# Moving the gelu-block shuffle DMAs from the sync queue to the gpsimd queue

A Trainium2 kernel in raw Bass, reviewed for correctness before it was run.

## The reference

~~~python
import jax
import jax.numpy as jnp
from jax import lax
import numpy as np
D_MODEL = 2048
BATCH = 1
SEQ = 256
DEPTH = 2
MIX_WIDTH = D_MODEL
MLSTM_WIDTH = MIX_WIDTH // 2
MLSTM_HEADS = 4
MLSTM_DV = MLSTM_WIDTH // MLSTM_HEADS
MLSTM_DK = MLSTM_DV // 2
MLSTM_CHUNK = 64
POOL_WIDTH = MIX_WIDTH - MLSTM_WIDTH
POOL_WINDOWS = (2, 4, 8, 16)
POOL_GROUP = POOL_WIDTH // len(POOL_WINDOWS)
EVEN_SIZES = (MLSTM_HEADS * MLSTM_DK, MLSTM_HEADS * MLSTM_DK, MLSTM_WIDTH, MLSTM_WIDTH, MLSTM_HEADS, MLSTM_HEADS, POOL_WIDTH)
EVEN_IN = sum(EVEN_SIZES)
GLA_HEADS = 4
GLA_DK_TOTAL = D_MODEL // 2
GLA_DV_TOTAL = D_MODEL
GLA_DK = GLA_DK_TOTAL // GLA_HEADS
GLA_DV = GLA_DV_TOTAL // GLA_HEADS
GLA_GATE_RANK = 16
GLA_TAU = 16.0
GLA_CHUNK = 32
ODD_SIZES = (GLA_DK_TOTAL, GLA_DK_TOTAL, GLA_DV_TOTAL, GLA_DV_TOTAL, GLA_GATE_RANK)
ODD_IN = sum(ODD_SIZES)
PEER_KEYS = 128
PEER_EXPERTS = PEER_KEYS * PEER_KEYS
PEER_HEADS = 8
PEER_QDIM = 256
PEER_HALF = PEER_QDIM // 2
PEER_TOPK = 16
PEER_BLOCK = 128
N_EVEN = (DEPTH + 1) // 2
N_ODD = DEPTH // 2
EPS = 1e-6
kernel_name = 'hybrid_mlstm_pool_gla_peer'
def _split(z, sizes):
    return jnp.split(z, np.cumsum(sizes)[:-1].tolist(), axis=-1)
def rmsnorm(x, g):
    xf = x.astype(jnp.float32)
    y = xf * lax.rsqrt(jnp.mean(xf * xf, axis=-1, keepdims=True) + EPS)
    return (y * g.astype(jnp.float32)).astype(x.dtype)
def headnorm(x, g):
    H, d = x.shape[-2:]
    y = x * lax.rsqrt(jnp.mean(x * x, axis=-1, keepdims=True) + EPS)
    return y * g.astype(jnp.float32).reshape(H, d)
def _to_chunks(a, L):
    nc = a.shape[2] // L
    a = a.reshape(a.shape[:2] + (nc, L) + a.shape[3:])
    return jnp.moveaxis(a, 2, 0)
def _from_chunks(a):
    a = jnp.moveaxis(a, 0, 2)
    return a.reshape(a.shape[:2] + (a.shape[2] * a.shape[3],) + a.shape[4:])
def mlstm_chunkwise(q, k, v, i_pre, f_pre):
    f32 = jnp.float32
    B, H, S, DK = q.shape
    DV = v.shape[-1]
    L = MLSTM_CHUNK
    q = q.astype(f32)
    k = k.astype(f32) * (DK ** -0.5)
    v = v.astype(f32)
    ig = i_pre.astype(f32)
    lf = jax.nn.log_sigmoid(f_pre.astype(f32))
    causal = jnp.tril(jnp.ones((L, L), dtype=bool))
    def step(carry, inp):
        C, n, m = carry
        q_, k_, v_, i_, f_ = inp
        b = jnp.cumsum(f_, axis=-1)
        dmat = jnp.where(causal, b[..., :, None] - b[..., None, :] + i_[..., None, :], -jnp.inf)
        inter = b + m[..., None]
        m_t = jnp.maximum(jnp.max(dmat, axis=-1), inter)
        a_inter = jnp.exp(inter - m_t)
        s = jnp.einsum('bhtd,bhsd->bhts', q_, k_) * jnp.exp(dmat - m_t[..., None])
        num = jnp.einsum('bhts,bhsv->bhtv', s, v_) + a_inter[..., None] * jnp.einsum('bhvd,bhtd->bhtv', C, q_)
        den = jnp.sum(s, axis=-1) + a_inter * jnp.einsum('bhd,bhtd->bht', n, q_)
        h = num / jnp.maximum(jnp.abs(den), jnp.exp(-m_t))[..., None]
        bL = b[..., -1]
        dec = bL[..., None] - b + i_
        m_new = jnp.maximum(bL + m, jnp.max(dec, axis=-1))
        wk = jnp.exp(dec - m_new[..., None])
        sc = jnp.exp(bL + m - m_new)
        C_new = sc[..., None, None] * C + jnp.einsum('bhs,bhsv,bhsd->bhvd', wk, v_, k_)
        n_new = sc[..., None] * n + jnp.einsum('bhs,bhsd->bhd', wk, k_)
        return (C_new, n_new, m_new), h
    init = (jnp.zeros((B, H, DV, DK), f32), jnp.zeros((B, H, DK), f32), jnp.zeros((B, H), f32))
    xs = (_to_chunks(q, L), _to_chunks(k, L), _to_chunks(v, L), _to_chunks(ig, L), _to_chunks(lf, L))
    _, h = lax.scan(step, init, xs)
    return _from_chunks(h)
def multiscale_pool(p, w_pool, pool_scale):
    f32 = jnp.float32
    S = p.shape[1]
    pf = p.astype(f32)
    cs = jnp.pad(jnp.cumsum(pf, axis=1), ((0, 0), (1, 0), (0, 0)))
    t = jnp.arange(S)
    outs = []
    for g, w in enumerate(POOL_WINDOWS):
        sl = slice(g * POOL_GROUP, (g + 1) * POOL_GROUP)
        c = cs[..., sl]
        lo = jnp.maximum(t + 1 - w, 0)
        cnt = jnp.minimum(t + 1, w).astype(f32)
        mixed = (c[:, 1:] - c[:, lo]) / cnt[:, None] - pf[..., sl]
        outs.append(jnp.einsum('bsc,cd->bsd', mixed, w_pool[g].astype(f32)))
    y = jnp.concatenate(outs, axis=-1) * pool_scale.astype(f32)
    return y.astype(p.dtype)
def gla_chunkwise(q, k, v, log_a):
    f32 = jnp.float32
    B, H, S, DK = q.shape
    DV = v.shape[-1]
    L = GLA_CHUNK
    q = q.astype(f32) * (DK ** -0.5)
    k = k.astype(f32)
    v = v.astype(f32)
    la = log_a.astype(f32)
    causal = jnp.tril(jnp.ones((L, L), dtype=bool))
    def step(St, inp):
        q_, k_, v_, a_ = inp
        b = jnp.cumsum(a_, axis=-2)
        rel = jnp.where(causal[..., None], b[..., :, None, :] - b[..., None, :, :], -jnp.inf)
        att = jnp.einsum('bhtd,bhsd,bhtsd->bhts', q_, k_, jnp.exp(rel))
        o = jnp.einsum('bhts,bhsv->bhtv', att, v_) + jnp.einsum('bhtd,bhdv->bhtv', q_ * jnp.exp(b), St)
        bL = b[..., -1:, :]
        S_new = jnp.exp(bL[..., 0, :])[..., None] * St + jnp.einsum('bhsd,bhsv->bhdv', k_ * jnp.exp(bL - b), v_)
        return S_new, o
    xs = (_to_chunks(q, L), _to_chunks(k, L), _to_chunks(v, L), _to_chunks(la, L))
    _, o = lax.scan(step, jnp.zeros((B, H, DK, DV), f32), xs)
    return _from_chunks(o)
def even_mixer(h, w_in, b_igate, b_fgate, head_gain, w_pool, pool_scale, w_out):
    B, S, _ = h.shape
    H = MLSTM_HEADS
    z = h @ w_in
    q, k, v, o, ig, fg, p = _split(z, EVEN_SIZES)
    def heads(a, d):
        return a.reshape(B, S, H, d).transpose(0, 2, 1, 3)
    hm = mlstm_chunkwise(heads(q, MLSTM_DK), heads(k, MLSTM_DK), heads(v, MLSTM_DV),
                         (ig + b_igate).transpose(0, 2, 1), (fg + b_fgate).transpose(0, 2, 1))
    hm = headnorm(hm.transpose(0, 2, 1, 3), head_gain).reshape(B, S, MLSTM_WIDTH)
    hm = hm * jax.nn.sigmoid(o.astype(jnp.float32))
    hp = multiscale_pool(p, w_pool, pool_scale)
    y = jnp.concatenate([hm.astype(h.dtype), hp], axis=-1)
    return y @ w_out
def odd_mixer(h, w_in, w_gate, b_gate, head_gain, w_out):
    B, S, _ = h.shape
    H = GLA_HEADS
    z = h @ w_in
    q, k, v, r, gl = _split(z, ODD_SIZES)
    log_a = jax.nn.log_sigmoid((gl @ w_gate + b_gate).astype(jnp.float32)) / GLA_TAU
    def heads(a, d):
        return a.reshape(B, S, H, d).transpose(0, 2, 1, 3)
    o = gla_chunkwise(heads(q, GLA_DK), heads(k, GLA_DK), heads(v, GLA_DV), heads(log_a, GLA_DK))
    o = headnorm(o.transpose(0, 2, 1, 3), head_gain).reshape(B, S, GLA_DV_TOTAL)
    y = (o * jax.nn.silu(r.astype(jnp.float32))).astype(h.dtype)
    return y @ w_out
def peer_ffn(h, w_q, sub_keys, u_tab, v_tab):
    f32 = jnp.float32
    B, S, D = h.shape
    hb = h.reshape((B * S) // PEER_BLOCK, PEER_BLOCK, D)
    keys = sub_keys.astype(f32)
    def block(xb):
        T = xb.shape[0]
        q = (xb @ w_q).reshape(T, PEER_HEADS, 2, PEER_HALF).astype(f32)
        s = jnp.einsum('thpc,hpnc->thpn', q, keys)
        sv, si = lax.top_k(s, PEER_TOPK)
        cand = (sv[:, :, 0, :, None] + sv[:, :, 1, None, :]).reshape(T, PEER_HEADS, PEER_TOPK * PEER_TOPK)
        cv, ci = lax.top_k(cand, PEER_TOPK)
        e1 = jnp.take_along_axis(si[:, :, 0], ci // PEER_TOPK, axis=-1)
        e2 = jnp.take_along_axis(si[:, :, 1], ci % PEER_TOPK, axis=-1)
        eid = e1 * PEER_KEYS + e2
        g = jax.nn.softmax(cv, axis=-1)
        u = jnp.take(u_tab, eid, axis=0)
        a = jnp.einsum('td,thkd->thk', xb, u).astype(f32)
        coef = (g * jax.nn.gelu(a, approximate=False)).astype(xb.dtype)
        vv = jnp.take(v_tab, eid, axis=0)
        return jnp.einsum('thk,thkd->td', coef, vv)
    y = lax.map(block, hb)
    return y.reshape(B, S, D)
def setup_inputs(seed: int = 0) -> dict:
    key = jax.random.key(seed)
    ks = jax.random.split(key, 21)
    f32 = jnp.float32
    def nrm(k, shape, std):
        return jax.random.normal(k, shape, f32) * std
    def gain(k, shape):
        return 1.0 + 0.02 * jax.random.normal(k, shape, f32)
    return {
        'x': jax.random.normal(ks[0], (BATCH, SEQ, D_MODEL), f32),
        'e_norm': gain(ks[1], (N_EVEN, D_MODEL)),
        'e_w_in': nrm(ks[2], (N_EVEN, D_MODEL, EVEN_IN), D_MODEL ** -0.5),
        'e_b_igate': nrm(ks[3], (N_EVEN, MLSTM_HEADS), 0.1),
        'e_b_fgate': 3.0 + nrm(ks[4], (N_EVEN, MLSTM_HEADS), 0.5),
        'e_head_gain': gain(ks[5], (N_EVEN, MLSTM_WIDTH)),
        'e_w_pool': nrm(ks[6], (N_EVEN, len(POOL_WINDOWS), POOL_GROUP, POOL_GROUP), POOL_GROUP ** -0.5),
        'e_pool_scale': gain(ks[7], (N_EVEN, POOL_WIDTH)),
        'e_w_out': nrm(ks[8], (N_EVEN, MIX_WIDTH, D_MODEL), MIX_WIDTH ** -0.5),
        'o_norm': gain(ks[9], (N_ODD, D_MODEL)),
        'o_w_in': nrm(ks[10], (N_ODD, D_MODEL, ODD_IN), D_MODEL ** -0.5),
        'o_w_gate': nrm(ks[11], (N_ODD, GLA_GATE_RANK, GLA_DK_TOTAL), GLA_GATE_RANK ** -0.5),
        'o_b_gate': nrm(ks[12], (N_ODD, GLA_DK_TOTAL), 0.1),
        'o_head_gain': gain(ks[13], (N_ODD, GLA_DV_TOTAL)),
        'o_w_out': nrm(ks[14], (N_ODD, GLA_DV_TOTAL, D_MODEL), GLA_DV_TOTAL ** -0.5),
        'f_norm': gain(ks[15], (DEPTH, D_MODEL)),
        'f_w_q': nrm(ks[16], (DEPTH, D_MODEL, PEER_HEADS * PEER_QDIM), D_MODEL ** -0.5),
        'f_sub_keys': nrm(ks[17], (DEPTH, PEER_HEADS, 2, PEER_KEYS, PEER_HALF), PEER_HALF ** -0.5),
        'f_u': nrm(ks[18], (DEPTH, PEER_EXPERTS, D_MODEL), D_MODEL ** -0.5),
        'f_v': nrm(ks[19], (DEPTH, PEER_EXPERTS, D_MODEL), PEER_HEADS ** -0.5),
        'final_norm': gain(ks[20], (D_MODEL,)),
    }
def reference(x, e_norm, e_w_in, e_b_igate, e_b_fgate, e_head_gain, e_w_pool, e_pool_scale, e_w_out,
              o_norm, o_w_in, o_w_gate, o_b_gate, o_head_gain, o_w_out,
              f_norm, f_w_q, f_sub_keys, f_u, f_v, final_norm):
    for layer in range(DEPTH):
        j = layer // 2
        if layer % 2 == 0:
            x = x + even_mixer(rmsnorm(x, e_norm[j]), e_w_in[j], e_b_igate[j], e_b_fgate[j], e_head_gain[j],
                               e_w_pool[j], e_pool_scale[j], e_w_out[j])
        else:
            x = x + odd_mixer(rmsnorm(x, o_norm[j]), o_w_in[j], o_w_gate[j], o_b_gate[j], o_head_gain[j], o_w_out[j])
        x = x + peer_ffn(rmsnorm(x, f_norm[layer]), f_w_q[layer], f_sub_keys[layer], f_u[layer], f_v[layer])
    return rmsnorm(x, final_norm)
_drawn_inputs = setup_inputs
def setup_inputs(seed=0):
    import zlib
    import numpy as np
    out = dict(_drawn_inputs(seed))
    spreads = {}
    factors = {'e_b_igate': 200.0, 'o_head_gain': 28.488, 'final_norm': 23.652}
    for name, (base, spread) in spreads.items():
        noise = np.random.default_rng([zlib.crc32(name.encode()), seed]).standard_normal(out[name].shape)
        drawn = base * np.exp(spread * noise) if base else spread * noise
        out[name] = jnp.asarray(drawn.astype(out[name].dtype))
    for name, factor in factors.items():
        out[name] = (out[name] * factor).astype(out[name].dtype)
    return out
~~~

## The kernel before

This version passed the check below.

Parts that the change does not touch are left out, as marked.

~~~python
from contextlib import ExitStack
import concourse.bass as bass
import numpy as np
from concourse import mybir
F32 = mybir.dt.float32
F32R = mybir.dt.float32r
BF16 = mybir.dt.bfloat16
U32 = mybir.dt.uint32
ALU = mybir.AluOpType
ACT = mybir.ActivationFunctionType
AX = mybir.AxisListType
P = 128
D = 2048
T = 256
TB = T // P
KB = D // P
EPS = 1e-6
M_HEADS, M_DK, M_DV = 4, 128, 256
M_WIDTH = M_HEADS * M_DV
POOL_WINDOWS = (2, 4, 8, 16)
POOL_GROUP = 256
G_HEADS, G_DK, G_DV = 4, 256, 512
G_RANK = 16
G_TAU = 16.0
G_SUB = 16
N_KEYS = 128
HEADS = 8
TOPK = 16
ITEMS = TB * HEADS
U_TURNS = N_KEYS // 4
SC_FIRST = U_TURNS // 2
DIRECT = 4 * (SC_FIRST - 1)
SC_TOKENS = 16
SC_TURNS = T // SC_TOKENS
WPARTS = 2
PIECES = 8
PIECE = KB * T // PIECES
BACK = 16
BACK_PIECE = KB * T // BACK
GAIN_PIECES = 8
GAIN_FROM = 5
V_TURN = 8
SHUFFLED = SC_FIRST - 2
QUADS = P // 32
SLAB = 1024
RING = 4
HELD = 3
NEG = -1e30
PHASES = [("qk", 0, 16), ("v", 0, 16), ("p", 0, 16), ("o", 0, 16), ("out", 0, 32), ("wq", 0, 32),
# ... lines 50 to 61 left out
DENSE = [sum(k for n, l, k in PHASES if l == layer and n not in ("u", "vt")) for layer in range(2)]
XT, HT = 0, 4096
E_Q, E_K, E_V, E_SO = 8192, 9216, 10240, 12288
E_PAD, E_PW = 16, 16 + T
E_PT, E_S2, E_S4 = 14336, 16512, 18688
E_PE, E_MASK, E_WPOOL, E_ICNT, E_WG = 20864, 22400, 22912, 24960, 25984
E_ROWS, E_SEL = 26560, 28352
O_Q, O_K, O_V, O_R, O_B, O_KE, O_QE, O_ATT = 8192, 10240, 12288, 16384, 20480, 22528, 26624, 28672
O_KX, O_QX = O_KE + 2048, O_KE + 3072
O_WGATE, O_WGL, O_GLT = 26624, 27648, 27904
O_TRI = O_Q
ONES = (29376, O_TRI + T)
F_GAIN, F_SCALED, F_OUT = 8192, 10240, 12288
K_TURNED = DIRECT * T
K_QS, K_TK, K_SC, K_KEYS = 20480, 20992, 24576, 30720
def decoder_kernel(nc, x_in, dense0, dense1, u0, u1, v_tab, keys, gains, last_gain, gates_in, w_pool, inv_count,
                   w_glow, w_gate, out):
    ctx = ExitStack()
    with ctx:
        def sb(name, shape, dt=F32):
            return ctx.enter_context(nc.sbuf_tensor(name, shape, dt))
        def S(name):
            return ctx.enter_context(nc.semaphore(name))
        spill = nc.dram_tensor("x_spill", (P, TB * D), F32).ap()
        big = sb("big", [P, 32768])
        act_hi_t = sb("act_hi_t", [P, KB, T], F32R)
        act_lo_t = sb("act_lo_t", [P, KB, T], F32R)
# ... lines 89 to 117 left out
        ps = ctx.enter_context(nc.psum_tensor("ps", [P, 8, 512], F32))
# ... lines 119 to 200 left out
        s_upright = S("s_upright")
        s_shuffled = [S(f"s_shuffled{b}") for b in range(2)]
        s_mix = S("s_mix")
        s_part = S("s_part")
        s_sum = S("s_sum")
# ... lines 206 to 210 left out
        def at(o, n, k=None):
            a = big[:, o:o + n]
            return a if k is None else a.rearrange("p (k t) -> p k t", k=k)
        def pool_bank(j):
            return ps[:, (5, 6, 7, 2)[j // 2], T * (j % 2):T * (j % 2) + T]
        SCORES_AT, OUTPUTS_AT = (0, 1, 3, 5), (2, 4, 6, 7)
        V_BANKS = ((2, 7), (0, 1))
        O_BANK = 3
        def o_sum(h):
            return ps[:, 5 + h % 2, 0:T]
        GLA_AT = 1
        KE_BUFS = 4
        def ke_buf(g):
            return at(O_V + 1024 * (g % KE_BUFS), 1024, 8)
        G_PER = P // G_SUB
# ... lines 226 to 231 left out
        CROSS = T // G_SUB
# ... lines 233 to 237 left out
        G_NORM = [0, 16, 32, 48]
        G_EH, G_PS, G_OH, G_BG = 64, 72, 80, 96
        N_CONSTS = 5
        POOL_CONSTS = 15
        IDENT_CONSTS = 3
        WG_W = 36
        BY_HALF = [(tb, c) for tb in range(TB) for c in range(4)]
        BY_GROUP = [(tb, c) for c in range(4) for tb in range(TB)]
        BY_BANK = [(tb, c) for c in range(2) for tb in range(TB)] + [(tb, c) for tb in range(TB) for c in (2, 3)]
        ROWS = {0: BY_HALF, 1: BY_GROUP, 2: BY_BANK, 3: BY_GROUP, 4: BY_BANK}
        FIRST_DONE = {k: max(n for n in range(8) if ROWS[k][n][0] == 0) + 1 for k in range(5)}
        OUT_BANKS = {0: ((2, 7), (0, 3)), 1: ((2, 7), (0, 1))}
        def turned(j):
            b, o = j // 4 * 2, P * (j % 4)
            return ps[:, b:b + 2, o:o + P]
        turned_t = at(K_TURNED, 2048).rearrange("p (i b e) -> p i b e", i=2, b=TB)
        def whole_turn(turn):
            a = big[:, 1024 * turn:1024 * (turn + 1)] if isinstance(turn, int) else big[:, bass.ds(turn * 1024, 1024)]
            return a.rearrange("p (a b q f) -> p q b a f", a=QUADS, b=TB, q=4)
        def expert_block(i, q):
            return whole_turn(i * 2 + q // 4)[:, q % 4]
        def xs(tb, c):
            return at(XT + D * tb + 512 * c, 512)
        def rows_added(k, n):
            return 8 * (k - 1) + n
        CHUNKS = KB // 2
        def lin(turn, m, a):
            return turn * m + a if isinstance(turn, int) else turn[0] * (3 * m) + (turn[1] * m + a)
        def before(turn):
            return turn - 1 if isinstance(turn, int) else (turn[0], turn[1] - 1)
        def fixed(turn):
            return turn if isinstance(turn, int) else turn[1]
        def u_bank(turn, tb):
            return 4 + (2 * fixed(turn) + tb) % 3
        UPRIGHT = 7
        FILL = {("h", 0): 0, ("y", 0): 1, ("k", 0): 2, ("h", 1): 3, ("y", 1): 4, ("k", 1): 5}
        block = ctx.enter_context(nc.Block())
        @block.sync
        def _(sp):
            for c in range(4):
                sp.dma_start(at(XT + 1024 * c, 1024), x_in[:, c // 2, 1024 * (c % 2):1024 * (c % 2 + 1)]).then_inc(s_x[c], 16)
            sp.dma_start(gain[:, :], gains).then_inc(s_gain, 16)
            def load(slot, n, src, wait=True):
                if wait:
                    sp.wait_ge(s_used, n - (RING - 1))
                sp.dma_start(w_raw[:, slot, :], src).then_inc(s_landed[slot], 16)
            for layer, (dense, u) in enumerate(((dense0, u0), (dense1, u1))):
                n0 = SLAB0["qk", layer]
                if layer == 0:
                    for s in range(RING):
                        load(s, s, dense[s], wait=False)
                with sp.Fori(1 if layer == 0 else 0, DENSE[layer] // RING) as i:
                    for s in range(RING):
                        load(s, i * RING + (n0 + s), dense[bass.ds(i * RING + s, 1)].rearrange("a p n -> (a p) n"))
                n0 = SLAB0["u", layer]
                def u_load(i, s):
                    load(s % RING, i * 8 + (n0 + s), u[bass.ds(i * 8 + s, 1)].rearrange("a p n -> (a p) n"))
                def shuffle(j, b, a):
                    sp.wait_ge(s_mix, j * 2 + (2 * U_TURNS * layer + 2))
                    for q in range(QUADS):
                        dst = big[32 * q:32 * (q + 1), bass.ds(j * 1024 + 256 * a, 256)]
                        sp.dma_start(dst.rearrange("p (b x) -> p b x", b=TB),
                                     turned_t[32 * a:32 * (a + 1), b, :, P * q:P * (q + 1)]).then_inc(s_shuffled[b], 16)
                with sp.Fori(0, 2) as i:
                    for s in range(8):
                        u_load(i, s)
                with sp.Fori(0, SHUFFLED // 2) as j:
                    for b in range(2):
                        for s in range(8):
                            u_load(j * 2 + (2 + b), s)
                            if 3 <= s < 7:
                                shuffle(j * 2 + b, b, s - 3)
                with sp.Fori(SC_FIRST, U_TURNS) as i:
                    for s in range(8):
                        u_load(i, s)
                n0 = SLAB0["vt", layer]
                vrows = v_tab[layer].rearrange("(e p) (h n) -> e p h n", p=P, h=2)
                with sp.Fori(0, (N_KEYS - 4) // 2) as i:
                    for s in range(RING):
                        load(s, i * RING + (n0 + s),
                             vrows[bass.ds(i * 2 + s // 2, 1), :, s % 2, :].rearrange("a p n -> (a p) n"))
                for s in range(8):
                    load(s % RING, n0 + 2 * (N_KEYS - 4) + s,
                         vrows[N_KEYS - 4 + s % 4:N_KEYS - 3 + s % 4, :, s // 4, :].rearrange("a p n -> (a p) n"))
            for tb in range(TB):
                for c in range(4):
                    if (tb, c) in ((1, 0), (1, 1)):
                        sp.wait_ge(s_fin_act, c + 1)
                    else:
                        sp.wait_ge(s_fin, 4 * tb + c + 1 - 2 * tb)
                    sp.dma_start(out[:, tb, 512 * c:512 * (c + 1)], at(F_OUT + D * tb + 512 * c, 512)).then_inc(s_out, 16)
            sp.wait_ge(s_out, 128)
        @block.gpsimd
        def _(pool):
            count = [0]
            def step(ins):
                ins.then_inc(s_pool, 1)
                count[0] += 1
                pool.wait_ge(s_pool, count[0])
            step(pool.memset(epst[:, :], EPS))
            step(pool.memset(ident[:, :], 0.0))
            step(pool.affine_select(out=ident[:, :], in_=ident[:, :], compare_op=ALU.not_equal, fill=1.0,
                                    base=0, pattern=[[-1, P]], channel_multiplier=1))
            assert count[0] == IDENT_CONSTS, count[0]
            step(pool.memset(at(ONES[0], P), 1.0))
            step(pool.memset(at(E_WG, 16 * WG_W), 0.0))
            wg = at(E_WG, 16 * WG_W, 16)
            step(pool.iota(iota[:, :], pattern=[[1, TOPK]], base=0, channel_multiplier=0,
                           allow_small_or_imprecise_dtypes=True))
            step(pool.iota(iota2[:, :, :], pattern=[[1, P], [0, 2]], base=0, channel_multiplier=0,
                           allow_small_or_imprecise_dtypes=True))
            step(pool.memset(at(E_MASK, 384), 0.0))
            for b in (0, 2):
                m = at(E_MASK + P * b, P)
                step(pool.affine_select(out=m, in_=m, compare_op=ALU.is_ge, fill=NEG, base=0,
                                        pattern=[[1, P]], channel_multiplier=-1))
            sel = big[0:4, E_SEL:E_SEL + 1024].rearrange("p (h t) -> p h t", h=4)
            step(pool.memset(sel, 0.0))
            step(pool.affine_select(out=sel, in_=sel, compare_op=ALU.not_equal, fill=1.0, base=0,
# ... lines 357 to 392 left out
                src = at(E_S2 if g % 2 == 0 else E_S4, 8 * E_PW, 8)[:, 2 * g:2 * g + 2, E_PAD:E_PW]
                pt = at(E_PT, 8 * E_PW, 8)[:, 2 * g:2 * g + 2, E_PAD:E_PW]
                inv = at(E_ICNT + T * g, T).unsqueeze(1).broadcast_to([P, 2, T])
                step(pool.tensor_tensor(src, src, inv, ALU.mult))
                pool.tensor_tensor(pt, src, pt, ALU.subtract).then_inc(s_mixed, 1)
            def exponents():
                b3 = at(O_B, 2048).rearrange("p (g t) -> p g t", t=G_SUB)
                b8 = at(O_B, 2048, 8)
                mid = G_SUB // 2 - 1
                pool.wait_ge(s_decay, 2)
                pool.tensor_tensor(at(O_QE, 2048).rearrange("p (g t) -> p g t", t=G_SUB), b3,
                                   b3[:, :, mid:mid + 1].broadcast_to([P, 128, G_SUB]), ALU.subtract).then_inc(s_karg, 1)
                for o, t in ((O_QX, P), (O_KX, 0)):
                    pool.tensor_tensor(at(o, 1024, 8), b8[:, :, t:t + P],
                                       b8[:, :, P - 1:P].broadcast_to([P, 8, P]), ALU.subtract).then_inc(s_karg, 1)
                for g in range(T // G_SUB):
                    s0, n = g // G_PER * P, G_SUB * (g % G_PER + 1)
                    ref = G_SUB * g + mid
                    if g >= KE_BUFS:
                        pool.wait_ge(s_att_ps, att_count(g - KE_BUFS))
                    pool.tensor_tensor(ke_buf(g)[:, :, 0:n], b8[:, :, s0:s0 + n],
                                       b8[:, :, ref:ref + 1].broadcast_to([P, 8, n]), ALU.subtract).then_inc(s_karg, 1)
            def triangle():
                pool.wait_ge(s_ke, exp_count(CROSS + 1))
                step(pool.memset(at(O_TRI, T), 1.0))
                step(pool.affine_select(out=at(O_TRI, P), in_=at(O_TRI, P), compare_op=ALU.is_ge, fill=0.0,
                                        base=0, pattern=[[1, P]], channel_multiplier=-1))
                pool.memset(at(ONES[1], P), 1.0).then_inc(s_tri, 1)
            def head_squares():
                for h in range(G_HEADS):
                    o = O_KE + 1024 * h
                    pool.wait_ge(s_osq, h + 1)
                    step(pool.tensor_tensor(at(o, 512), at(o, 512), at(o + 512, 512), ALU.add))
                    pool.tensor_tensor(at(o, T), at(o, T), at(o + T, T), ALU.add).then_inc(s_oadd, 1)
            for layer in range(2):
                if layer == 1:
                    whole(FILL["h", 1])
                    exponents()
                    triangle()
                    head_squares()
                pool.wait_ge(s_xadd, rows_added(2 * layer + 1, 8))
                for c in range(PIECES):
                    pool.wait_ge(s_used, SLAB0["wq", layer] + 3 * c + 1)
                    pool.dma_start(spill[:, PIECE * c:PIECE * (c + 1)], at(XT + PIECE * c, PIECE)).then_inc(s_spill, 16)
                pool.wait_ge(s_spill, 16 * PIECES * (layer + 1))
                pool.wait_ge(s_slots, layer + 1)
                pool.memset(at(K_TURNED + 2048, N_KEYS * T - K_TURNED - 2048), 1.0).then_inc(s_ones, 1)
                for b in range(2):
                    pool.wait_ge(s_shuffled[b], 256 * (SHUFFLED // 2 * (layer + 1)))
                pool.memset(at(K_TURNED, 2048), 1.0).then_inc(s_ones, 1)
                for c in range(BACK):
                    n = SLAB0["vt", layer] + 2 * KB + RING + 12 * c
                    piece = slice(BACK_PIECE * c, BACK_PIECE * (c + 1))
                    pool.wait_ge(s_used, n)
                    pool.dma_start(at(XT + BACK_PIECE * c, BACK_PIECE), spill[:, piece]).then_inc(s_reload, 16)
                    g = c - GAIN_FROM
                    if layer == 1 and 0 <= g < GAIN_PIECES:
                        w = D // GAIN_PIECES
                        pool.wait_ge(s_used, n + 6)
                        pool.dma_start(at(F_GAIN + w * g, w), last_gain[:, w * g:w * (g + 1)]).then_inc(s_last_gain, 16)
                if layer == 0:
                    pool.wait_ge(s_used, SLAB0["qk", 1])
                    pool.dma_start(at(O_WGL, 256), w_glow).then_inc(s_consts, 16)
                    pool.dma_start(big[0:G_RANK, O_WGATE:O_WGATE + 1024], w_gate).then_inc(s_consts, 16)
                    pool.dma_start(at(K_KEYS, 2048), keys[1]).then_inc(s_keys, 16)
        @block.scalar
        def _(act):
            pending = [None]
            count = [0]
            def chain(ins):
                ins.then_inc(s_act, 1)
                count[0] += 1
                act.wait_ge(s_act, count[0])
            def hi(slot, n):
                act.wait_ge(s_landed[slot], (n // RING + 1) * 16 if isinstance(n, int) else (n - slot) * 4 + 16)
                act.activation(w_hi[:, slot, :], w_raw[:, slot, :], ACT.Copy).then_inc(s_hi, 1)
            def flush():
                if pending[0]:
                    pending[0]()
                    pending[0] = None
            def ahead(n0):
                hi(0, n0)
                hi(1, n0 + 1)
                flush()
                hi(2, n0 + 2)
                hi(3, n0 + 3)
            def stream(name, layer, nblocks, evac, after=None):
                n0 = SLAB0[name, layer]
                evac(0)
                if after:
                    after(-1)
                def turn(i):
# ... lines 485 to 492 left out
                    if after:
                        after(i * 2 - 1)
                with act.Fori(1, nblocks // 2) as i:
                    turn(i)
                def last():
# ... lines 498 to 502 left out
            def block_to(name, layer, o, func=ACT.Copy, width=T, skip=0, scale=1.0, hi_part=None):
                n0 = SLAB0[name, layer]
                turnwise = [0]
                def evac(b):
                    if isinstance(b, int):
                        par = b % 2
                        dst = at(o + skip + b * width, T)
                    else:
                        par = 1 - turnwise[0] % 2
                        turnwise[0] += 1
                        dst = big[:, bass.ds(b * width + (o + skip), T)]
                    act.wait_ge(s_used, b * 2 + (n0 + 2))
                    act.activation(dst, bank(par, T), func, scale=scale).then_inc(s_evac, 1)
                return evac
            def v_groups(layer, ngroups, o, row):
# ... lines 518 to 583 left out
            def even():
# ... lines 585 to 595 left out
                ahead(SLAB0["v", 0])
                rows = lambda r: big[0:4, E_ROWS + T * r:E_ROWS + T * (r + 1)]
                act.wait_ge(s_grow, 1)
                chain(act.activation(rows(2), rows(1), ACT.Exp, scale=-1.0))
# ... lines 600 to 650 left out
            def odd():
                deviations(2, 4)
                norm(2, SLAB0["qk", 1])
                def gl_copy():
                    act.wait_ge(s_gl_ps, 1)
                    act.activation(big[0:G_RANK, O_GLT:O_GLT + T], ps[0:G_RANK, 7, 0:T], ACT.Copy).then_inc(s_gl, 1)
                def o_root(h):
                    act.wait_ge(s_ssq_ps, 2 + h + 1)
# ... lines 659 to 733 left out
            def experts(layer):
# ... lines 735 to 749 left out
                def sc_save(q):
# ... lines 751 to 756 left out
                    else:
                        par = s_turn[0] % 2
                        s_turn[0] += 1
                        act.wait_ge(s_sc_ps, q + (16 * layer + 2))
                        src = big[:, bass.ds(q * P + K_SC, 2048 + P)]
                        dst = src.rearrange("p (a n) -> p a n", n=P)[:, 0:17:16, :]
                        act.activation(dst, bank(2 + par, T, TB), ACT.Copy).then_inc(s_sc, 1)
                stream("wq", layer, 16, q_evac, after=sc_save)
                ahead(SLAB0["u", layer])
                ubase = SLAB0["u", layer]
                def gelu(i, tb, shuffled=False):
                    if tb == 0:
                        act.wait_ge(s_u_ps, lin(i, 1, U_TURNS * layer + 1))
                    else:
                        act.wait_ge(s_used, lin(i, 8, ubase + 8))
                    m = lin(i, 2, 2 * U_TURNS * layer + tb)
                    if shuffled or (isinstance(i, int) and i == SHUFFLED and tb == 0):
                        if not (isinstance(m, int) and m == 0):
                            act.wait_ge(s_mix, m)
                    else:
                        act.wait_ge(s_upright, lin(i, 2, (2 * U_TURNS - 2 * SHUFFLED) * layer + tb - 2 * SHUFFLED))
                    if shuffled:
                        act.activation(stage[:, :].rearrange("p (a q e) -> p q a e", a=QUADS, q=4),
                                       bank(u_bank(i, tb)).rearrange("p (q a e) -> p q a e", a=QUADS, q=4),
                                       ACT.Gelu).then_inc(s_gelu, 1)
                    else:
                        act.activation(stage[:, :], bank(u_bank(i, tb)), ACT.Gelu).then_inc(s_gelu, 1)
                def weighted(i, s):
                    act.wait_ge(s_key1, lin(i, 8, 8 * (SC_TURNS * layer - SC_FIRST) + s + 1))
                    b = s % 2
                    for x in range(2):
                        t = lin(i, SC_TOKENS, 2 * s + x - SC_FIRST * SC_TOKENS)
                        for c in range(WPARTS):
                            w = jw[:, c, t:t + 1] if isinstance(i, int) else jw[:, c, bass.ds(t, 1)]
                            ins = act.activation(hot1[:, b, x, c, :], key1[:, b, :, x], ACT.Copy, scale=w.bitcast(F32))
                    ins.then_inc(s_hot1, 1)
# ... lines 793 to 797 left out
                def u_turn(i, scattering=False, first=0):
                    for s in range(first, 8):
                        hi(s % 4, lin(i, 8, ubase + s))
                        if scattering:
# ... lines 802 to 804 left out
                            weighted(i, s)
                        shuffled = not scattering and not (isinstance(i, int) and i > SHUFFLED)
                        if s == 1:
                            gelu(before(i), 0, shuffled)
# ... lines 809 to 812 left out
                u_turn(1)
                with act.Fori(0, (SC_FIRST - 4) // 3) as j:
                    for c in range(2, 5):
                        u_turn((j, c))
# ... lines 817 to 820 left out
                u_turn(SC_FIRST, True)
                with act.Fori(0, 4) as j:
                    for c in range(SC_FIRST + 1, SC_FIRST + 4):
                        u_turn((j, c), True)
                for i in range(SC_FIRST + 13, U_TURNS):
                    u_turn(i, True)
                vbase = SLAB0["vt", layer]
                def c_hi(i, q, buf):
                    act.activation(act_hi_t[:, buf, :].rearrange("p (b a f) -> p b a f", b=TB, a=QUADS),
                                   expert_block(i, q), ACT.Copy).then_inc(s_chi, 1)
                def first_hi(tb):
                    return act.activation(act_hi_t[:, 0, P * tb:P * (tb + 1)].rearrange("p (a f) -> p a f", a=QUADS),
                                          expert_block(0, 0)[:, tb], ACT.Copy)
                last = U_TURNS - 1
                hi(0, vbase)
                halves(last, 3 - 4 * SC_FIRST, 2)
# ... lines 837 to 854 left out
                root_table()
                act.wait_ge(s_mix, 2 * U_TURNS * (layer + 1))
                with act.Fori(1, N_KEYS // V_TURN - 1) as i:
                    v_blocks(i, range(V_TURN))
                i = N_KEYS // V_TURN - 1
# ... lines 860 to 878 left out
        def _(dve):
# ... lines 880 to 891 left out
            def stream(name, layer, nslabs):
                n0 = SLAB0[name, layer]
                with dve.Fori(1, nslabs // RING) as i:
                    for s in range(RING):
                        lo(s, i * RING + (n0 + s))
# ... lines 897 to 952 left out
            def even():
# ... lines 954 to 964 left out
                ahead(SLAB0["v", 0])
                rows = lambda r: big[0:4, E_ROWS + T * r:E_ROWS + T * (r + 1)]
                dve.wait_ge(s_consts, 16 * N_CONSTS)
                dve.wait_ge(s_pool, POOL_CONSTS)
# ... lines 969 to 1168 left out
            def topk_steps(i):
                src = at(K_SC + 256 * i, 256) if isinstance(i, int) else big[:, bass.ds(i * 256 + K_SC, 256)]
                yield lambda: tk_chain(dve.tensor_copy(tk(0, 256), src))
                for p in range(2):
# ... lines 1173 to 1199 left out
                else:
                    de = e12[:, :, bass.ds(i, 1), :].rearrange("p c a k -> p c (a k)")
                    dc = cv[:, bass.ds(i, 1), :].rearrange("p a k -> p (a k)")
                yield lambda: tk_chain(dve.tensor_reduce(de, pick.rearrange("p (c k j) -> p c k j", c=2, j=TOPK), AX.X, ALU.add))
                yield lambda: tk_chain(dve.tensor_copy(dc, tv))
            def experts(layer):
                norm(2 * layer + 1, FILL["k", layer], SLAB0["wq", layer])
                ubase = SLAB0["u", layer]
                done = SC_TURNS * layer
                mixed0, spread0 = 2 * U_TURNS * layer, SC_TURNS * 4 * layer
                def mix(i, tb, spreads=0):
                    m = 2 * U_TURNS * layer + tb
                    dve.wait_ge(s_upright, i * 2 + (m + 1) - 2 * SHUFFLED * (layer + 1))
                    rows = whole_turn(i)[:, :, tb]
                    new = bank(UPRIGHT).rearrange("p (q a f) -> p q a f", q=4, a=QUADS)
                    if isinstance(i, int) and i < SC_FIRST - 1 or spreads is None:
                        dve.tensor_copy(rows, new).then_inc(s_mix, 1)
                    else:
                        dve.wait_ge(s_g, spreads)
                        dve.tensor_tensor(rows, rows, new, ALU.mult).then_inc(s_mix, 1)
                def turn_quads(i, tb, b):
                    dve.wait_ge(s_gelu, i * 2 + (2 * U_TURNS * layer + tb + 1))
                    if tb == 0 and not (isinstance(i, int) and i < 2 and layer == 0):
                        dve.wait_ge(s_shuffled[b], i * 128 + (256 * (SHUFFLED // 2 * layer) - 128 * b))
                    dve.transpose(turned_t[:, b, tb, :], stage[:, :]).then_inc(s_mix, 1)
                def topk_turn(item, n0, slabs, turn=None, b=None):
                    steps = list(topk_steps(item))
# ... lines 1227 to 1236 left out
                qbase = SLAB0["wq", layer]
                with dve.Fori(1, 4) as i:
                    for s in range(RING):
                        lo(s, i * RING + (qbase + s))
# ... lines 1241 to 1248 left out
                for b in range(2):
                    topk_turn(2 + b, ubase + 8 * (1 + b), range(8), b, b)
                with dve.Fori(1, SHUFFLED // 2) as i:
                    for b in range(2):
                        topk_turn(i * 2 + (2 + b), i * 16 + (ubase + 8 * (1 + b)), range(8), i * 2 + b, b)
# ... lines 1254 to 1275 left out
                def spread(n, mixed):
                    dve.wait_ge(s_mix, mixed + mixed0)
                    dve.wait_ge(s_sum, n + spread0)
                    t0 = n * 4 - 4
                    grid = at(0, N_KEYS * T).rearrange("p (c a b q f) -> p b a c q f", a=QUADS, b=TB, q=4, f=32)
                    dst = grid[:, t0 // P, t0 % P // 32, :, :, t0 % 32:t0 % 32 + 4]
                    dve.tensor_tensor(dst, dst, whole_w[:, :, :].rearrange("p (c q) k -> p c q k", q=4),
                                      ALU.mult).then_inc(s_g, 1)
                def one_hots(i, s):
                    dve.wait_ge(s_hot_free, i * 8 + (done * 8 + s + 1))
                    t0, b = i * SC_TOKENS + 2 * s, s % 2
                    num = jt[:, :, t0:t0 + 2] if isinstance(i, int) else jt[:, :, bass.ds(t0, 2)]
                    dve.tensor_tensor(key1[:, b, :, :], iota2[:, :, :], num[:, 0, :].unsqueeze(1).broadcast_to([P, P, 2]),
                                      ALU.is_equal).then_inc(s_key1, 1)
# ... lines 1290 to 1308 left out
                for b in range(2):
                    dve.wait_ge(s_shuffled[b], 256 * (SHUFFLED // 2 * (layer + 1)))
                one_hots(0, 0)
                mix(SC_FIRST - 2, 1)
# ... lines 1313 to 1319 left out
                def quads(x):
                    return x.rearrange("p (b a f) -> p b a f", b=TB, a=QUADS)
                def c_lo(i, q, buf):
                    dve.wait_ge(s_chi, i * V_TURN + (m0 + q + 1))
# ... lines 1324 to 1330 left out
                gathered(last - 1, 2)
                spread(last - 1, 2 * (U_TURNS - 1))
                dve.wait_ge(s_chi_first, layer + 1)
                first_lo(0).then_inc(s_clo_first, 1)
                gathered(last, 3)
                spread(last, 2 * (U_TURNS - 1))
                dve.wait_ge(s_chi, m0 + 1)
                first_lo(1).then_inc(s_clo, 1)
                mix(U_TURNS - 1, 0, last + (spread0 + 4))
                lo(1, vbase + 1)
                c_lo(0, 1, 1)
                mix(U_TURNS - 1, 1, last + (spread0 + 4))
                lo(2, vbase + 2)
                lo(3, vbase + 3)
# ... lines 1345 to 1349 left out
                v_blocks(0, range(2, V_TURN))
                with dve.Fori(1, N_KEYS // V_TURN - 1) as i:
                    v_blocks(i, range(V_TURN))
                v_blocks(N_KEYS // V_TURN - 1, range(V_TURN - 4))
# ... lines 1354 to 1408 left out
        def _(pe):
# ... lines 1410 to 1423 left out
            def gemm(name, layer, nblocks, fill=None, between=None, strict=False):
# ... lines 1425 to 1435 left out
                if between:
                    between(0)
                with pe.Fori(1, nblocks // 2) as i:
                    blk(i, 0)
                    if between:
# ... lines 1441 to 1500 left out
            def even():
# ... lines 1502 to 1510 left out
                v_groups(0, 2)
                sel = big[0:4, E_SEL:E_SEL + 1024].rearrange("p (h t) -> p h t", h=4)
                rows = lambda r: big[0:4, E_ROWS + T * r:E_ROWS + T * (r + 1)]
                def scores(h):
                    if h == 0:
# ... lines 1516 to 1577 left out
            def odd():
# ... lines 1579 to 1585 left out
                def gate(r):
# ... lines 1587 to 1589 left out
                    for j in range(4 * r, 4 * r + 4):
                        b = 7 if j % 4 < 2 else 2
                        ins = pe.matmul(ps[:, b, T * (j % 2):T * (j % 2) + T],
                                        big[0:G_RANK, O_WGATE + P * j:O_WGATE + P * (j + 1)],
                                        big[0:G_RANK, O_GLT:O_GLT + T], start=True, stop=True)
                    ins.then_inc(s_pre_ps, 1)
                def group(g):
# ... lines 1597 to 1674 left out
            def experts(layer):
                pe.wait_ge(s_keys, 16 * (layer + 1))
                def key_scores(q, par=None):
                    par = q % 2 if par is None else par
                    pe.wait_ge(s_evac, q + (BLOCK0["wq", layer] + 1))
                    if not (isinstance(q, int) and q < 2):
                        pe.wait_ge(s_sc, q + 16 * layer)
                    rhs = at(K_KEYS + P * q, P) if isinstance(q, int) else big[:, bass.ds(q * P + K_KEYS, P)]
                    for tb in range(TB):
                        ins = pe.matmul(ps[:, 2 + par, P * tb:P * (tb + 1)], at(K_QS + T * par + P * tb, P), rhs,
# ... lines 1685 to 1688 left out
                def u_slab(i, s):
                    pe.wait_ge(s_lo, lin(i, 8, u0_ + s + 1))
                    for tb in range(TB):
                        t, o = slice(P * tb, P * (tb + 1)), bank(u_bank(i, tb))
                        if s == 0:
                            m = lin(i, 2, 2 * U_TURNS * layer + tb - 2)
                            if not (isinstance(m, int) and m <= 0):
                                pe.wait_ge(s_gelu, m)
# ... lines 1697 to 1704 left out
                def upright(i, tb):
                    m = lin(i, 2, 2 * U_TURNS * layer + tb)
                    pe.wait_ge(s_gelu, lin(i, 2, 2 * U_TURNS * layer + tb + 1))
                    if not (isinstance(m, int) and m == 0):
                        pe.wait_ge(s_mix, m)
                    for q in range(4):
                        ins = pe.transpose(ps[:, UPRIGHT, P * q:P * (q + 1)], stage[:, P * q:P * (q + 1)], ident[:, :])
                    ins.then_inc(s_upright, 1)
                def u_turn(i, scattering=False):
                    for s in range(8):
# ... lines 1715 to 1717 left out
                        if isinstance(i, int) and i == SC_FIRST - 1:
                            slots(s)
                        if s in (1, 3) and (scattering or isinstance(i, int) and i > SHUFFLED):
                            upright(before(i), s // 2)
                def slots(s):
# ... lines 1723 to 1746 left out
                u_turn(1)
                with pe.Fori(0, (SC_FIRST - 4) // 3) as j:
                    for c in range(2, 5):
                        u_turn((j, c))
                u_turn(SC_FIRST - 2)
                u_turn(SC_FIRST - 1)
                u_turn(SC_FIRST, True)
                with pe.Fori(0, 4) as j:
                    for c in range(SC_FIRST + 1, SC_FIRST + 4):
                        u_turn((j, c), True)
                for i in range(SC_FIRST + 13, U_TURNS):
                    u_turn(i, True)
                v0, m0 = SLAB0["vt", layer], N_KEYS * layer
# ... lines 1760 to 1766 left out
                def v_blocks(i, blocks):
                    for q in blocks:
# ... lines 1769 to 1771 left out
                        for half in range(2):
                            s = 2 * q + half
                            if first:
                                upright(U_TURNS - 1, half)
                            pe.wait_ge(s_lo, i * 2 * V_TURN + (v0 + s + 1))
                            for tb in range(TB):
# ... lines 1778 to 1782 left out
                                for n in range(2):
                                    if first and not half and tb == 0:
                                        pe.wait_ge(s_sum, SC_TURNS * 4 * (layer + 1) - 1 + n)
                                    if first and half and tb == 1 and n == 1:
                                        pe.wait_ge(s_mix, 2 * U_TURNS * (layer + 1))
                                    ins = v_piece(s, half, q, tb, n, first)
                            ins.then_inc(s_used, 1)
                v_blocks(0, range(V_TURN))
                with pe.Fori(1, N_KEYS // V_TURN - 1) as i:
                    v_blocks(i, range(V_TURN))
                v_blocks(N_KEYS // V_TURN - 1, range(V_TURN - 4))
# ... lines 1794 to 1815 left out
INPUTS = ["x_in", "dense0", "dense1", "u0", "u1", "v_tab", "keys", "gains", "last_gain", "gates_in", "w_pool", "inv_count",
          "w_glow", "w_gate"]
def lay_out(x, e_norm, e_w_in, e_b_igate, e_b_fgate, e_head_gain, e_w_pool, e_pool_scale, e_w_out,
# ... lines 1819 to 1826 left out
    def table(u):
        return u.reshape(U_TURNS, 512, 8, 2, P).transpose(0, 2, 4, 3, 1).reshape(2 * N_KEYS, P, SLAB)
    def column(g):
        return g.reshape(-1, P).T
# ... lines 1831 to 1855 left out
def kernel(**inputs):
# ... lines 1857 to 1860 left out
    args = [nc.dram_tensor(f"in_{n}", arrays[n].shape, F32, kind="ExternalInput").ap() for n in INPUTS]
    out = nc.dram_tensor("out_0", (P, TB, D), F32, kind="ExternalOutput").ap()
# ... lines 1863 to 1867 left out
~~~

## The change

In the first 14 expert turns, the vector engine transposes gelu results into two alternating buffers in `turned_t`, and 16 small DMAs per turn move them to their places in `big`. These DMAs and their waits sat between the expert-weight loads on the sync queue, so a late transpose could hold up the weight stream. The change gives them to the gpsimd queue, which is free after the spill, in one loop over pairs of turns. The sync queue is left with one plain loop of `u_load` over all 32 turns.

~~~diff
--- before.py
+++ after.py
@@ -291,24 +291,9 @@
                         load(s, i * RING + (n0 + s), dense[bass.ds(i * RING + s, 1)].rearrange("a p n -> (a p) n"))
                 n0 = SLAB0["u", layer]
                 def u_load(i, s):
                     load(s % RING, i * 8 + (n0 + s), u[bass.ds(i * 8 + s, 1)].rearrange("a p n -> (a p) n"))
-                def shuffle(j, b, a):
-                    sp.wait_ge(s_mix, j * 2 + (2 * U_TURNS * layer + 2))
-                    for q in range(QUADS):
-                        dst = big[32 * q:32 * (q + 1), bass.ds(j * 1024 + 256 * a, 256)]
-                        sp.dma_start(dst.rearrange("p (b x) -> p b x", b=TB),
-                                     turned_t[32 * a:32 * (a + 1), b, :, P * q:P * (q + 1)]).then_inc(s_shuffled[b], 16)
-                with sp.Fori(0, 2) as i:
-                    for s in range(8):
-                        u_load(i, s)
-                with sp.Fori(0, SHUFFLED // 2) as j:
-                    for b in range(2):
-                        for s in range(8):
-                            u_load(j * 2 + (2 + b), s)
-                            if 3 <= s < 7:
-                                shuffle(j * 2 + b, b, s - 3)
-                with sp.Fori(SC_FIRST, U_TURNS) as i:
+                with sp.Fori(0, U_TURNS) as i:
                     for s in range(8):
                         u_load(i, s)
                 n0 = SLAB0["vt", layer]
                 vrows = v_tab[layer].rearrange("(e p) (h n) -> e p h n", p=P, h=2)
@@ -434,8 +419,17 @@
                 for c in range(PIECES):
                     pool.wait_ge(s_used, SLAB0["wq", layer] + 3 * c + 1)
                     pool.dma_start(spill[:, PIECE * c:PIECE * (c + 1)], at(XT + PIECE * c, PIECE)).then_inc(s_spill, 16)
                 pool.wait_ge(s_spill, 16 * PIECES * (layer + 1))
+                with pool.Fori(0, SHUFFLED // 2) as j:
+                    for b in range(2):
+                        for a in range(QUADS):
+                            pool.wait_ge(s_mix, j * 2 + (2 * U_TURNS * layer + 2 * b + 2))
+                            for q in range(QUADS):
+                                dst = big[32 * q:32 * (q + 1), bass.ds(j * 2048 + (1024 * b + 256 * a), 256)]
+                                pool.dma_start(dst.rearrange("p (b x) -> p b x", b=TB),
+                                               turned_t[32 * a:32 * (a + 1), b, :, P * q:P * (q + 1)]
+                                               ).then_inc(s_shuffled[b], 16)
                 pool.wait_ge(s_slots, layer + 1)
                 pool.memset(at(K_TURNED + 2048, N_KEYS * T - K_TURNED - 2048), 1.0).then_inc(s_ones, 1)
                 for b in range(2):
                     pool.wait_ge(s_shuffled[b], 256 * (SHUFFLED // 2 * (layer + 1)))
~~~

## The check

The check is the build for the chip, then a run in the instruction-level simulator with its race detector on. The run must end, and the outputs must be finite and agree with the reference within bounds. The ways it can end:

A. it passes
B. a data race: two accesses to the same memory (SBUF, PSUM or DRAM) that nothing orders, a PSUM bank conflict among them
C. a semaphore race: a wait that different increments can meet, or an increment or clear that is not ordered with a wait and can change what the wait sees
D. deadlock or hang: instructions wait on each other for ever, whether the build finds the cycle, the simulator stops, or the run times out
E. NaN or inf turns up in an output or on the way
F. wrong values: finite, but they differ from the reference by more than the check allows
G. a read of memory that was never written or still holds another tile's data, or an access out of bounds
H. the build refuses the kernel: no space, an operand or instruction that the hardware rules do not allow, or a check of the builder such as low-precision accumulation
I. the chip stops the program with an error

## The review, before the run

**Sizes.** `U_TURNS` is 32, `SC_FIRST` is 16 and `SHUFFLED` is 14. The new loop `pool.Fori(0, SHUFFLED // 2)` therefore has 7 trips of two turns, and turn = 2j+b.

**Weight loads.** The old split covered turns 0–1, 2–15 and 16–31. `sp.Fori(0, U_TURNS)` covers the same 256 slabs with the same slot and the same `s_used` wait. Safe.

**Destination.** The old offset was turn·1024 + 256a. The new `j * 2048 + (1024 * b + 256 * a)` is equal to it. The end, 14336, lies below `K_TURNED` = 15360. Safe.

**Spill against shuffle.** The first destinations overlap the x rows at `XT`. The gpsimd queue now waits for all of `s_spill` before the loop, so those reads have finished. Safe.

**Totals.** Each buffer gets 7·16·16 = 1792 increments per layer. That matches `256 * (SHUFFLED // 2 * (layer + 1))` in the gpsimd and vector streams. Safe.

**Deadlock.** The spill waits on `s_used` only up to the 22nd of 32 wq slabs. The shuffle waits on `s_mix`, and `s_slots` comes after it. No visible vector wait before the shuffles needs a later gpsimd step. The new thresholds are never higher than the old ones, so they add no blocking.

**Legality.** Register-offset DMAs from gpsimd use SBUF operands with the partition in dim 0 and unchanged patterns. No new build obstacle is visible.

**The wait on the transposes: least trust.** `turn_quads` raises `s_mix` once per token block, so turn i is complete at 64·layer + 2i + 2. The old call passed `j * 2 + b` as the turn to a helper that waited for twice that plus 2, which is 4j + 2b + 2. The new line is `pool.wait_ge(s_mix, j * 2 + (2 * U_TURNS * layer + 2 * b + 2))`, but here j counts pairs. The coefficient should be 4.

For layer 0:

| j, b | turn | waits for | needs |
|---|---|---|---|
| 0, 0 | 0 | 2 | 2 |
| 0, 1 | 1 | 4 | 4 |
| 1, 0 | 2 | 4 | 6 |
| 1, 1 | 3 | 6 | 8 |
| 6, 1 | 13 | 16 | 28 |

At j=1, b=0 the wait for 4 is already met by turn 1. gpsimd then issues reads of `turned_t[32 * a:32 * (a + 1), 0, ...]`, while nothing orders them after turn 2's `dve.transpose(turned_t[:, b, tb, :], stage[:, :])`. They may read turn 0's data, a half-written buffer or the right data, depending on timing.

**Reverse direction.** For turn 2 the vector engine waits for `s_shuffled[0]` ≥ 2·128 = 256, which is exactly turn 0's 16 DMAs. In the old order turn 2's DMAs could not start before that wait had passed, because they needed `s_mix` = 6. Now they can be in flight at the same time and add to the same semaphore. Their increments can stand in for unfinished DMAs of turn 0. The DMA page of the Trainium skill warns that DMAs in flight on one semaphore can meet a wait before the earlier one has landed. The buffer is thus unprotected both ways: read too early and overwritten too early.

This is a second symptom of the same low threshold, so a semaphore-race report is the main rival to a data-race report. The unordered read and write of `turned_t` is the direct conflict. A happens-before detector sees it at the second trip in layer 0, whatever the simulated timing.

**Numerics.** The arithmetic is unchanged. Without a detector, stale blocks would put wrong gelu values into many expert coefficients, finite but wrong.

Chances: A 3%, B 64%, C 22%, D 2%, E 1%, F 5%, G 1%, H 1%, I 1%.

Forecast: B.

## The result

The version failed with a semaphore race.

~~~text
SemaphoreRace: DVE (I-6513) waits for semaphore $189 s_shuffled0 >= 256, which can be met by Pool (I-604) (incremented it to 16), Pool (I-611) (incremented it to 32), Pool (I-618) (incremented it to 48), Pool (I-625) (incremented it to 64), Pool (I-633) (incremented it to 80), Pool (I-640) (incremented it to 96), Pool (I-647) (incremented it to 112), Pool (I-654) (incremented it to 128), Pool (I-662) (incremented it to 144), Pool (I-669) (incremented it to 160), Pool (I-676) (incremented it to 176), Pool (I-683) (incremented it to 192), Pool (I-691) (incremented it to 208), Pool (I-698) (incremented it to 224), Pool (I-705) (incremented it to 240), Pool (I-712) (incremented it to 256) and also by Pool (I-691) (incremented it to 208), Pool (I-698) (incremented it to 224), Pool (I-705) (incremented it to 240), Pool (I-712) (incremented it to 256), Pool (I-604) (incremented it to 272), Pool (I-611) (incremented it to 288), Pool (I-618) (incremented it to 304), Pool (I-625) (incremented it to 320), Pool (I-633) (incremented it to 336), Pool (I-640) (incremented it to 352), Pool (I-647) (incremented it to 368), Pool (I-654) (incremented it to 384), Pool (I-662) (incremented it to 400), Pool (I-669) (incremented it to 416), Pool (I-676) (incremented it to 432), Pool (I-683) (incremente [cut]
~~~

## The repair

A later version passed the same check. Against the failing version:

~~~diff
--- before.py
+++ after.py
@@ -417,19 +417,19 @@
                     head_squares()
                 pool.wait_ge(s_xadd, rows_added(2 * layer + 1, 8))
                 for c in range(PIECES):
                     pool.wait_ge(s_used, SLAB0["wq", layer] + 3 * c + 1)
                     pool.dma_start(spill[:, PIECE * c:PIECE * (c + 1)], at(XT + PIECE * c, PIECE)).then_inc(s_spill, 16)
                 pool.wait_ge(s_spill, 16 * PIECES * (layer + 1))
                 with pool.Fori(0, SHUFFLED // 2) as j:
                     for b in range(2):
                         for a in range(QUADS):
-                            pool.wait_ge(s_mix, j * 2 + (2 * U_TURNS * layer + 2 * b + 2))
+                            pool.wait_ge(s_mix, j * 4 + (2 * U_TURNS * layer + 2 * b + 2))
                             for q in range(QUADS):
                                 dst = big[32 * q:32 * (q + 1), bass.ds(j * 2048 + (1024 * b + 256 * a), 256)]
                                 pool.dma_start(dst.rearrange("p (b x) -> p b x", b=TB),
                                                turned_t[32 * a:32 * (a + 1), b, :, P * q:P * (q + 1)]
                                                ).then_inc(s_shuffled[b], 16)
                 pool.wait_ge(s_slots, layer + 1)
                 pool.memset(at(K_TURNED + 2048, N_KEYS * T - K_TURNED - 2048), 1.0).then_inc(s_ones, 1)
                 for b in range(2):
                     pool.wait_ge(s_shuffled[b], 256 * (SHUFFLED // 2 * (layer + 1)))
~~~

## Why

**The fault.** The line is `pool.wait_ge(s_mix, j * 2 + (2 * U_TURNS * layer + 2 * b + 2))`. In the version before, `shuffle(j * 2 + b, b, s - 3)` passed a turn number, and the helper's `j * 2` doubled it. In the new loop `j` counts pairs of turns, so turn i is 2j + b.

Each shuffled turn raises `s_mix` twice, once per call of `turn_quads`. Turn i is therefore complete at 64·layer + 2i + 2 = 64·layer + 4j + 2b + 2. The new wait asks for 2j less than that. It is exact at j = 0 and first too low at j = 1. The destination offset was converted correctly, to `j * 2048`; the wait was not.

**How the message arises.** Among the printed lines, the only vector wait on `s_shuffled[0]` that can be for 256 is in `turn_quads`. Its value there is `i * 128 + (256 * (SHUFFLED // 2 * layer) - 128 * b)`, and i = 2, b = 0, layer 0 gives 256. That wait guards turn 2's first write into buffer 0. It is meant to be met by turn 0's 16 DMAs of 16 each.

The tool's first list is exactly those 16, from I-604 (to 16) to I-712 (to 256). The same I-604 appears again as "incremented it to 272". The seventeenth increment of this semaphore is trip j = 1, b = 0, a = 0, q = 0, which is the first DMA of turn 2.

In the gpsimd stream, turn 1 waits for `s_mix` ≥ 4 and turn 2 then waits for the same 4. Turn 2's DMAs can therefore be issued at once, without the vector engine having passed its wait for 256. They add to the semaphore that this wait is counting, so the count no longer shows that turn 0's DMAs have finished. That is the reported race.

The same low value also leaves `turned_t` unprotected. Turn 2's DMAs may read buffer 0 before turn 2's transposes have written it. The run shows no report of that. In the vector stream the first conflicting write, `dve.transpose(turned_t[:, b, tb, :], stage[:, :])`, comes after the `s_shuffled` wait that was rejected. It is likely, though not shown, that this is why the semaphore report came first.

**The repair.** The single changed line replaces `j * 2` by `j * 4`. At j = 1, b = 0 the wait becomes 6, and 6 needs both of turn 2's transposes. The first of those stands behind the vector wait for 256. No increment to 272 can then begin until that wait has passed, so only turn 0's DMAs can meet it.

The same value also orders the DMA reads after the transposes they depend on. The line cures both hazards and does not merely silence the check. No other line changes. The move to the gpsimd queue and the merged `sp.Fori(0, U_TURNS)` loop remain in the version that passed, so neither is at fault.

**Not settled.** The message is cut. Why its second list begins at I-691, and not at an earlier DMA of turn 0, is not shown. Whether a data race would be reported if the semaphore check were absent is not run. Layer 1 has the same deficit with a base of 64, but the printed part of the message does not speak of it.

## On a chip

Yes, it could do harm: by the code, from the second pair on a shuffle DMA may read `turned_t` before its transpose has run, which puts stale gelu values into `big`. The DMA page of the Trainium skill adds that two DMAs in flight on one semaphore can let a wait pass before the earlier one has landed, seen on trn2, so a buffer could also be overwritten while it is still being read. No chip run of this kernel is shown.

## The review in hindsight

The review found the cause: the line, the coefficient 4, the first bad trip (j = 1, b = 0), and turn 2's increments standing in for turn 0's at the wait for 256. It chose B at 64% and gave C 22%.

The step that picked the wrong letter was "A happens-before detector sees it at the second trip in layer 0". It assumed that the `turned_t` conflict would be met first, without placing the two checks in the vector stream. `turn_quads` has the `s_shuffled` wait before the `dve.transpose`. Turn 2's early DMA read conflicts with nothing until that transpose writes, because turn 0's write is ordered by `s_mix` ≥ 2. The first ambiguous wait thus precedes the first conflicting write in code order.

The review called the semaphore report a "second symptom" of the threshold. By the order of these lines it was the nearer one.

## What to carry to other kernels

When a loop is regrouped, so that its variable counts pairs and no longer single turns, convert every expression that uses the variable: semaphore thresholds as well as addresses. Tabulate the first two trips, since an error in the coefficient vanishes at trip 0. For a semaphore that is reused on every round of a buffer (here each of the two buffers has its own), check that the next round's increments cannot start until the wait on the previous round has passed. If they can, and both rounds' increments come from DMAs that can be in flight at the same time, expect a semaphore race at that wait, possibly ahead of the data race on the buffer it guards.
